# A change to a kernel

A Trainium2 kernel in Tile for eight cores. Each change is traced through the code before it is run; then its result is given, and at the end why.

## The reference

~~~python
import jax, jax.numpy as jnp
from jax import lax
import numpy as np
D_MODEL = 1024
BATCH = 1
SEQ = 128
DEPTH = 1
DEC_BATCH = 1
DEC_SEQ = 512
PAST_LEN = 128
GRID_W = 64
HEAD_DIM = 64
ATTN_DIM = D_MODEL // 2
N_HEADS = ATTN_DIM // HEAD_DIM
N_KV = 2
KV_GROUP = N_HEADS // N_KV
KV_DIM = N_KV * HEAD_DIM
CONV_DIM = D_MODEL - ATTN_DIM
CONV_WIDTH = 3
D_FF = -(-(8 * D_MODEL) // (3 * 256)) * 256
IN_DIM = ATTN_DIM + 2 * KV_DIM + 3 * CONV_DIM
ROT_PAIRS = HEAD_DIM // 4
ROPE_THETA = 10000.0
Q_BLOCK = 128
RMS_EPS = 1e-6
kernel_name = "hymba_diffusion_prefix_step"
def _rms(x, g):
    xf = x.astype(jnp.float32)
    y = xf * lax.rsqrt(jnp.mean(xf * xf, axis=-1, keepdims=True) + RMS_EPS)
    return (y * g.astype(jnp.float32)).astype(x.dtype)
def _axial_rope_tables(n_tokens, dtype):
    rows = n_tokens // GRID_W
    row = jnp.repeat(jnp.arange(rows, dtype=jnp.float32), GRID_W)
    col = jnp.tile(jnp.arange(GRID_W, dtype=jnp.float32), rows)
    inv = 1.0 / (ROPE_THETA ** (jnp.arange(ROT_PAIRS, dtype=jnp.float32) / ROT_PAIRS))
    ang = jnp.stack([row[:, None] * inv, col[:, None] * inv], axis=1)
    return jnp.cos(ang).astype(dtype), jnp.sin(ang).astype(dtype)
def _apply_rope(x, cos, sin):
    b, s, h, _ = x.shape
    xr = x.reshape(b, s, h, 2, 2, ROT_PAIRS)
    x1, x2 = xr[..., 0, :], xr[..., 1, :]
    c = cos[None, :, None]
    sn = sin[None, :, None]
    out = jnp.stack([x1 * c - x2 * sn, x1 * sn + x2 * c], axis=-2)
    return out.reshape(b, s, h, HEAD_DIM)
def _block_attention(q, k, v):
    b, s = q.shape[:2]
    nb = s // Q_BLOCK
    qb = q.reshape(b, nb, Q_BLOCK, N_KV, KV_GROUP, HEAD_DIM).transpose(1, 0, 2, 3, 4, 5)
    scale = HEAD_DIM ** -0.5
    def one_block(qblk):
        sc = jnp.einsum("bqkgd,btkd->bkgqt", qblk, k).astype(jnp.float32) * scale
        p = jax.nn.softmax(sc, axis=-1).astype(v.dtype)
        return jnp.einsum("bkgqt,btkd->bqkgd", p, v)
    out = lax.map(one_block, qb)
    return out.transpose(1, 0, 2, 3, 4, 5).reshape(b, s, ATTN_DIM)
def _short_conv(u, w):
    up = jnp.pad(u, ((0, 0), (1, 1), (0, 0)))
    return w[0] * up[:, :-2] + w[1] * up[:, 1:-1] + w[2] * up[:, 2:]
def _mixer(h, rope, ctx_k, ctx_v, w_in, q_norm, k_norm, conv_w, attn_out_norm, conv_out_norm, w_out):
    b, s, _ = h.shape
    proj = h @ w_in
    q, k, v, gb, gc, u = jnp.split(
        proj, np.cumsum([ATTN_DIM, KV_DIM, KV_DIM, CONV_DIM, CONV_DIM]).tolist(), axis=-1)
    q = _rms(q.reshape(b, s, N_HEADS, HEAD_DIM), q_norm)
    k = _rms(k.reshape(b, s, N_KV, HEAD_DIM), k_norm)
    v = v.reshape(b, s, N_KV, HEAD_DIM)
    if rope is None:
        attn = _block_attention(q, k, v)
    else:
        cos, sin = rope
        q_r = _apply_rope(q, cos, sin)
        k_r = _apply_rope(k, cos, sin)
        k_all = jnp.concatenate([ctx_k, k_r], axis=1)
        v_all = jnp.concatenate([ctx_v, v], axis=1)
        attn = _block_attention(q_r, k_all, v_all)
    y_conv = gb * _short_conv(gc * u, conv_w)
    merged = jnp.concatenate([_rms(attn, attn_out_norm), _rms(y_conv, conv_out_norm)], axis=-1)
    return merged @ w_out, k, v
def _layer(x, cond, rope, ctx_k, ctx_v, norm_mix, norm_ffn, w_ada, b_ada, w_in, q_norm, k_norm,
           conv_w, attn_out_norm, conv_out_norm, w_out, w_gate_up, w_down):
    mod = (jax.nn.silu(cond) @ w_ada + b_ada)[:, None, :]
    sh1, sc1, g1, sh2, sc2, g2 = jnp.split(mod, 6, axis=-1)
    h = _rms(x, norm_mix) * (1 + sc1) + sh1
    mix, k, v = _mixer(h, rope, ctx_k, ctx_v, w_in, q_norm, k_norm, conv_w,
                       attn_out_norm, conv_out_norm, w_out)
    x = x + g1 * mix
    h2 = _rms(x, norm_ffn) * (1 + sc2) + sh2
    gate, up = jnp.split(h2 @ w_gate_up, 2, axis=-1)
    x = x + g2 * ((jax.nn.silu(gate) * up) @ w_down)
    return x, k, v
def setup_float32(seed: int = 0) -> dict:
    key = jax.random.key(0)
    ks = jax.random.split(key, 20)
    f = jnp.float32
    nrm = lambda k, shape, s: jax.random.normal(k, shape, f) * s
    return {
        "x_prompt": nrm(ks[0], (BATCH, SEQ, D_MODEL), 1.0),
        "x_sample": nrm(ks[1], (DEC_BATCH, DEC_SEQ, D_MODEL), 1.0),
        "c": nrm(ks[2], (DEC_BATCH, D_MODEL), 1.0),
        "cache_k": nrm(ks[3], (DEC_BATCH, DEPTH, PAST_LEN, N_KV, HEAD_DIM), 1.0),
        "cache_v": nrm(ks[4], (DEC_BATCH, DEPTH, PAST_LEN, N_KV, HEAD_DIM), 1.0),
        "c_ctx": nrm(ks[5], (D_MODEL,), 1.0),
        "norm_mix": 1.0 + nrm(ks[6], (DEPTH, D_MODEL), 0.02),
        "norm_ffn": 1.0 + nrm(ks[7], (DEPTH, D_MODEL), 0.02),
        "w_ada": nrm(ks[8], (DEPTH, D_MODEL, 6 * D_MODEL), 0.5 * D_MODEL ** -0.5),
        "b_ada": nrm(ks[9], (DEPTH, 6 * D_MODEL), 0.02),
        "w_in": nrm(ks[10], (DEPTH, D_MODEL, IN_DIM), D_MODEL ** -0.5),
        "q_norm": 1.0 + nrm(ks[11], (DEPTH, HEAD_DIM), 0.02),
        "k_norm": 1.0 + nrm(ks[12], (DEPTH, HEAD_DIM), 0.02),
        "conv_w": nrm(ks[13], (DEPTH, CONV_WIDTH, CONV_DIM), CONV_WIDTH ** -0.5),
        "attn_out_norm": 1.0 + nrm(ks[14], (DEPTH, ATTN_DIM), 0.02),
        "conv_out_norm": 1.0 + nrm(ks[15], (DEPTH, CONV_DIM), 0.02),
        "w_out": nrm(ks[16], (DEPTH, D_MODEL, D_MODEL), D_MODEL ** -0.5),
        "w_gate_up": nrm(ks[17], (DEPTH, D_MODEL, 2 * D_FF), D_MODEL ** -0.5),
        "w_down": nrm(ks[18], (DEPTH, D_FF, D_MODEL), D_FF ** -0.5),
    }
def reference_float32(x_prompt, x_sample, c, cache_k, cache_v, c_ctx, norm_mix, norm_ffn, w_ada, b_ada,
              w_in, q_norm, k_norm, conv_w, attn_out_norm, conv_out_norm, w_out, w_gate_up, w_down):
    rope = _axial_rope_tables(x_sample.shape[1], x_sample.dtype)
    cond_ctx = c_ctx[None, :]
    xp = x_prompt
    xs = x_sample
    new_k, new_v = [], []
    for l in range(DEPTH):
        params = (norm_mix[l], norm_ffn[l], w_ada[l], b_ada[l], w_in[l], q_norm[l], k_norm[l],
                  conv_w[l], attn_out_norm[l], conv_out_norm[l], w_out[l], w_gate_up[l], w_down[l])
        xp, k_l, v_l = _layer(xp, cond_ctx, None, None, None, *params)
        new_k.append(k_l)
        new_v.append(v_l)
        xs, _, _ = _layer(xs, c, rope, cache_k[:, l], cache_v[:, l], *params)
    ctx_k = jnp.stack(new_k, axis=1)
    ctx_v = jnp.stack(new_v, axis=1)
    return (xp, xs, ctx_k, ctx_v)
_drawn_inputs = setup_float32
def setup_float32(seed=0):
    import zlib
    import numpy as np
    out = dict(_drawn_inputs(seed))
    spreads = {}
    factors = {'norm_mix': 2.856,
     'norm_ffn': 8.0,
     'q_norm': 8.0,
     'k_norm': 3.159,
     'attn_out_norm': 8.0,
     'conv_out_norm': 8.0}
    for name, (base, spread) in spreads.items():
        noise = np.random.default_rng([zlib.crc32(name.encode()), seed]).standard_normal(out[name].shape)
        drawn = base * np.exp(spread * noise) if base else spread * noise
        out[name] = __import__('jax').numpy.asarray(drawn.astype(out[name].dtype))
    for name, factor in factors.items():
        out[name] = (out[name] * factor).astype(out[name].dtype)
    return out
def setup_inputs():
    return {k: jnp.asarray(v).astype(jnp.bfloat16) for k, v in setup_float32(0).items()}
def reference(**inputs):
    out = reference_float32(**{k: v.astype(jnp.float32) for k, v in inputs.items()})
    return jax.tree.map(lambda v: v.astype(jnp.bfloat16), out)
~~~

## The kernel

This version passes the check below. Parts that the changes do not touch are left out, as marked.

~~~python
import numpy as np
import ml_dtypes
import concourse.bass as bass
from concourse import mybir
BF = mybir.dt.bfloat16
F32 = mybir.dt.float32
AF = mybir.ActivationFunctionType
OP = mybir.AluOpType
AX = mybir.AxisListType
EPS = 1e-6
R8 = ("core_a", "core_b", "hbm")
def input_shard_spec():
    return {
        "x_prompt": (None, R8, None),
        "c": (None, R8),
        "c_ctx": (R8,),
        "w_ada": (None, R8, None),
        "w_down": (None, R8, None),
        "conv_w": (None, None, R8),
        "cache_k": (None, None, None, "core_a", None),
        "cache_v": (None, None, None, "core_a", None),
    }
def _rope():
    inv = 1.0 / (10000.0 ** (np.arange(16, dtype=np.float32) / np.float32(16)))
    pos = np.arange(512)
    row = (pos // 64).astype(np.float32)
    col = (pos % 64).astype(np.float32)
    ang = np.stack([row[:, None] * inv, col[:, None] * inv], axis=1).astype(np.float32)
    c, s = np.cos(ang), np.sin(ang)
    C = np.stack([c, c], axis=2).reshape(4, 128, 64).transpose(1, 0, 2)
    S = np.stack([-s, s], axis=2).reshape(4, 128, 64).transpose(1, 0, 2)
    return np.ascontiguousarray(np.stack([C, S], axis=1)).reshape(128, 512).astype(np.float32)
ID, BD, ON, SEL = 0, 128, 256, 384
NCONST = SEL + 64
def _consts():
    t = np.zeros((128, NCONST), np.float32)
    t[:, ID:ID + 128] = np.eye(128)
    t[:64, BD:BD + 64] = 1.0 / 512
    t[64:, BD + 64:BD + 128] = 1.0 / 512
    t[:, ON:ON + 128] = 1.0 / 1024
    for g in range(2):
        for p in range(128):
            t[p, SEL + g * 32 + g * 16 + p % 16] = 1.0
    return t.astype(ml_dtypes.bfloat16)
FT = [(0, 128), (128, 128), (256, 96)]
GRP = [(0, 0, 16), (1, 16, 32), (1, 48, 32)]
def kernel(tc, ins, outs):
    nc = tc.nc
    V, A, P, T, SY = nc.vector, nc.scalar, nc.gpsimd, nc.tensor, nc.sync
    d_const = nc.inline_tensor(_consts(), name="cst")
    d_rope = nc.inline_tensor(_rope(), name="ropet")
    with tc.sbuf_pool(name="sb", bufs=1) as sb, tc.psum_pool(name="ps", bufs=1) as pp:
        def t_(shape, name, dt=BF, tag=None):
            return sb.tile(shape, dt, name=name, tag=tag or name)
        def ps(shape, bank, dt=F32):
            return pp.tile(shape, dt, name=f"ps{bank}", tag=f"b{bank}")
        m1a = t_([128, 8, 32], "m1a", F32)
        m2a = t_([128, 8, 64], "m2a", F32)
        mg = [t_([128, 8, w], f"mg{i}") for i, (_, _, w) in enumerate(GRP)]
        h2r = [t_([128, 8, 8, w], f"h2r{i}") for i, (_, _, w) in enumerate(GRP)]
        rv = [t_([128, w // 16, 1024], f"rv{i}") for i, (_, _, w) in enumerate(GRP)]
# ... lines 62 to 64 left out
        with tc.collective(replica_groups=[list(range(8))], shared_outs=[s[:] for s in shared],
                           sems=20) as cc, tc.manual_schedule():
            sems = list(cc.sems)
            def send(dst, src, **kw):
                s = sems.pop(0)
                n = cc.remote_dma_broadcast_einops(dst, src, remote_sem=s, **kw)
                return lambda: cc.wait_inc(s, n, acquire=[dst])
# ... lines 72 to 105 left out
            def loads_0():
                SY.dma_start(out=wqkv[:, :, 0, :], in_=win[:, :, bass.ds(pid * 64, 64)])
                SY.dma_start(out=wqkv[:, :, 1, :], in_=win[:, :, bass.ds(grp * 64 + 512, 64)])
            def loads_0b():
                SY.dma_start(out=wqkv[:, :, 2, :], in_=win[:, :, bass.ds(grp * 64 + 640, 64)])
                for t in range(3):
                    SY.dma_start(out=wc[:, :, t, :], in_=win[:, :, bass.ds(pid * 64 + (768 + 512 * t), 64)])
# ... lines 113 to 129 left out
            def loads_2():
                for t in range(2):
                    SY.dma_start(out=wgu[:, :, t, :], in_=wg_d[:, :, bass.ds(pid * 352 + 2816 * t, 352)])
            def loads_3():
                for f, (o, n) in enumerate(FT):
                    SY.dma_start(out=wd[0:n, f, :], in_=ins["w_down"][0, o:o + n, :])
# ... lines 136 to 140 left out
            ident = cst[:, ID:ID + 128]
            def keep_warm(n, bank):
                pt = ps([128, 512], bank)
                for _ in range(n):
                    T.matmul(pt[:], warm[:, 0:128], warm[:], start=True, stop=True)
            def rsqrt(out, src, tmp, scale=1.0):
                A.activation(tmp, src, AF.Ln, scale=scale, bias=eps[0:src.shape[0], :])
                A.activation(out, tmp, AF.Exp, scale=-0.5)
# ... lines 149 to 161 left out
            def ada_bias():
                pvt = ps([128, 56], 7, BF)
                T.transpose(pvt[:], vec[:], cst[0:56, ID:ID + 56])
                V.tensor_copy(vT[:], pvt[:])
                V.tensor_scalar(b8[:], vT[:, 0:48], 0.125, None, OP.mult)
                for o in (8, 32):
                    V.tensor_scalar(b8[:, o:o + 8], b8[:, o:o + 8], 0.125, None, OP.add)
            def ada_send(c0, n, recv, name, w, bank, gate=None):
                pt = ps([128, n, 4], bank)
                for j in range(n):
                    T.matmul(pt[:, j, :], w[:, j * 128:(j + 1) * 128], cs[:].rearrange("p a b -> p (a b)"), start=True, stop=True)
                if c0 == 0:
                    ada_bias()
                part = t_([128, n, 2], name + "p", F32)
                V.tensor_tensor(part[:], pt[:, :, 0:2], b8[:, c0:c0 + n].unsqueeze(2).to_broadcast([128, n, 2]), OP.add)
                V.tensor_tensor(part[:], pt[:, :, 2:4], part[:], OP.add)
                if gate is not None:
                    V.tensor_copy(gate, part[0:1, 0, 0:1])
                return send(recv[:], part[:].rearrange("p a b -> p (a b)"), repeat="R p c -> S p R c")
            def ada_recv(wait, n, recv, name):
                wait()
                m = t_([128, n, 2], name, F32)
                V.tensor_reduce(m[:].rearrange("p a b -> p (a b)"), recv[:].rearrange("p r c -> p c r"), AX.X, OP.add)
                return m
            loads_0()
            w1 = ada_send(0, 16, m1a, "m1", wa, 6, gate=wqkv[0:1, 0, 2, 0:1])
            loads_0b()
            ssx = t_([80, 1], "ssx", F32)
# ... lines 190 to 194 left out
            rsqrt(rx[:, 0:1], ssx[:], rx[:, 1:2], scale=1.0 / 1024)
            V.tensor_scalar(dgf[:], cst[0:80, ID:ID + 80], rx[:, 0:1], None, OP.mult)
            V.tensor_copy(dg[:, 0, :], dgf[:])
            V.tensor_tensor(dg[:, 1, :], dgf[:], dg[:, 0, :], OP.subtract)
            xtp = [ps([128, 2, 80], (6, 7, 3, 5)[q]) for q in range(4)]
            for k in range(8):
                for t in range(2):
                    T.matmul(xtp[k // 2][:, k % 2, :], xo[:, k * 128:(k + 1) * 128], dg[:, t, :], start=(t == 0), stop=(t == 1))
            xT = t_([128, 8, 80], "xT")
            pt = ps([128, 8, 80], 4, BF)
            for k in range(8):
                T.transpose(pt[:, k, :], xo[:, k * 128:(k + 1) * 128], cst[0:80, ID:ID + 80])
            keep_warm(9, 0)
            m1 = ada_recv(w1, 16, m1a, "m1")
            sh1 = m1[:, 0:8, :]
            a1 = t_([128, 8, 2], "a1", F32)
            V.tensor_tensor(a1[:], m1[:, 8:16, :], nm.unsqueeze(2).to_broadcast([128, 8, 2]), OP.mult)
            hown = t_([128, 8, 80], "hown")
            wx = []
            for q in range(2):
                for b in range(2):
                    for kk in range(2):
                        k = 4 * q + 2 * b + kk
                        src = xtp[2 * q + b][:, kk, :]
                        for c, sl in ((1, slice(16, 80)), (0, slice(0, 16))):
                            if b:
                                A.activation(hown[:, k, sl], src[:, sl], AF.Identity, bias=sh1[:, k, c:c + 1], scale=a1[:, k, c:c + 1])
                            else:
                                V.tensor_scalar(hown[:, k, sl], src[:, sl], a1[:, k, c:c + 1], sh1[:, k, c:c + 1], OP.mult, OP.add)
                wx.append(send(hX[q][:], hown[:, 4 * q:4 * q + 4, :], repeat="R p k t -> S p R k t"))
            V.tensor_copy(rtab[0:1, 0, 0, 0:1], hown[0:1, 7, 0:1])
            loads_1()
# ... lines 227 to 231 left out
            def relayout(k):
                q, kk = k // 4, k % 4
                A.copy(hP[:, k, :].rearrange("p (r u) -> p r u", r=8), hX[q][:, :, kk, 0:16])
                V.tensor_copy(hS[:, k, :].rearrange("p (g r u) -> p r g u", g=2, r=8),
                              hX[q][:, :, kk, 16:80].rearrange("p r (g u) -> p r g u", g=2))
# ... lines 237 to 247 left out
            def half(ap, h):
                r = ap.rearrange("p t (a h i) -> p t a h i", a=2, h=2)
                return r[:, :, :, h, :]
            for h in range(2):
                P.tensor_copy(half(gks[:], h), half(gkf[:], 1 - h))
            CT = t_([128, 4, 2, 64], "CT", F32)
            ST = t_([128, 4, 2, 64], "ST", F32)
# ... lines 255 to 257 left out
            pq = pp.tile([128, 4, 256], F32, name="pq", tag="b12")
            catT = [t_([128, 8, w], f"catT{i}") for i, (_, _, w) in enumerate(GRP)]
            def conv_z(n, gcs, u, name):
                z = t_([128, n + 2], name + "z", F32)
                V.memset(z[64:128, 0:1], 0.0)
                V.memset(z[64:128, n + 1:n + 2], 0.0)
                q = n // 2
                for h in range(2):
                    V.tensor_tensor(z[64:128, 1 + q * h:1 + q * h + q], gcs[64:128, q * h:q * h + q], u[64 * h:64 * h + 64, :], OP.mult)
                y = t_([128, n], name + "y", F32)
                A.activation(y[64:128, :], z[64:128, 1:n + 1], AF.Copy, scale=vT2[64:128, 17:18])
                return z, y
            def conv_y(zy, o, n, gb, dst):
                z, y = zy
                ys = y[64:128, o:o + n]
                V.scalar_tensor_tensor(ys, z[64:128, o:o + n], vT2[64:128, 16:17], ys, OP.mult, OP.add)
                V.scalar_tensor_tensor(ys, z[64:128, o + 2:o + n + 2], vT2[64:128, 18:19], ys, OP.mult, OP.add)
                V.tensor_tensor(dst[64:128], ys.rearrange("p (s u) -> p s u", s=8), gb.rearrange("p (s u) -> p s u", s=8), OP.mult)
# ... lines 276 to 308 left out
            pdum = ps([128, 512], 5)
            def dummy(n):
                for _ in range(n):
                    T.matmul(pdum[:], warm[:, 0:128], warm[:], start=True, stop=True)
# ... lines 313 to 317 left out
            kvo = t_([128, 2, 2, 64], "kvo")
            def rope1(a, sl):
                V.tensor_tensor(tcs[:, a, sl], pqv[:, sl, a, :], CT[:, sl, a, :], OP.mult)
                for h in range(2):
                    V.tensor_tensor(half(tss[:, a, sl], h), half(pqv[:, sl, a, :], 1 - h), half(ST[:, sl, a, :], h), OP.mult)
                V.tensor_tensor(tcs[:, a, sl], tcs[:, a, sl], tss[:, a, sl], OP.add)
            def rope2(a, sl):
                n = sl.stop - sl.start
                V.tensor_tensor(qkr[:, a, sl], tcs[:, a, sl], rr[:, 0, a, sl].unsqueeze(2).to_broadcast([128, n, 64]), OP.mult)
            lo, hi = slice(0, 2), slice(2, 4)
            gcs = t_([128, 512], "csg", F32)
            gps = t_([128, 128], "gps", F32)
            A.activation(sqs[:, :, 1, :], pqv[:, :, 1, :], AF.Square)
            V.tensor_tensor(tcs[:, 1], pqv[:, :, 1, :], CT[:, :, 1, :], OP.mult)
            V.tensor_reduce(ss[:, 1, :], sqs[:, :, 1, :], AX.X, OP.add)
            A.activation(sqs[:, :, 0, :], pqv[:, :, 0, :], AF.Square)
            rsqrt(rr[:, 0, 1], ss[:, 1], rr[:, 1, 1], scale=1.0 / 64)
            for h in range(2):
                V.tensor_tensor(half(tss[:, 1], h), half(pqv[:, :, 1, :], 1 - h), half(ST[:, :, 1, :], h), OP.mult)
            V.tensor_tensor(tcs[:, 1], tcs[:, 1], tss[:, 1], OP.add)
            A.copy(gcs[64:128, :], pcA[64:128, :])
            rope2(1, slice(0, 4))
            for j in range(4):
                T.transpose(pkt[:, j, :], qkr[:, 1, j, :], ident)
            V.tensor_reduce(ss[:, 0, :], sqs[:, :, 0, :], AX.X, OP.add)
            rsqrt(rr[:, 0, 0], ss[:, 0], rr[:, 1, 0], scale=1.0 / 64)
            A.copy(kTa[:, 0:5, :], pkt[:, 0:5, :])
            A.copy(vaug[:, 0:4, 0:64], pqv[:, :, 2, :])
            dummy(4)
            rope1(0, lo)
            rope2(0, lo)
            for j in range(2):
                T.transpose(pqt[:, j, :], qkr[:, 0, j, :], ident)
            A.copy(qTa[:, 0:2, :], pqt[:, 0:2, :])
            dummy(1)
            A.activation(sqp[:, 0:2, :].rearrange("p a b -> p (a b)"), pP[:, 0:128], AF.Square)
            rope1(0, hi)
            rope2(0, hi)
            V.tensor_reduce(ssp[:, 0:2], sqp[:, 0:2], AX.X, OP.add)
            A.copy(gps[64:128, :], pP[64:128, 192:320])
            rsqrt(rrp[:, 0, 0:2], ssp[:, 0:2], rrp[:, 1, 0:2], scale=1.0 / 64)
            sc = ps([128, 4, 128], 5)
            s01 = pp.tile([128, 2, 512], F32, name="s01", tag="b12")
            nmj = t_([128, 4, 2], "nmj", F32)
            nmx = t_([128, 5], "nmx")
            pTj = t_([128, 2, 5, 256], "pTj")
            rec = t_([64, 2, 2, 256], "rec", F32)
            s2 = ps([128, 512], 6)
            s3 = ps([128, 512], 7)
            sj = [s01[:, 0, :], s01[:, 1, :], s2[:], s3[:]]
            def scores(j):
                T.matmul(sj[j], qTa[:, j, :], kTa[:, 0:4, :].rearrange("p a b -> p (a b)"), start=True, stop=True)
                T.matmul(sc[:, j, :], qTa[:, j, :], kTa[:, 4, :], start=True, stop=True, skip_group_check=True)
            def maxes(j):
                V.tensor_reduce(nmj[:, j, 0:1], sj[j], AX.X, OP.max, negate=True)
                V.tensor_reduce(nmj[:, j, 1:2], sc[:, j, :], AX.X, OP.max, negate=True)
                V.tensor_tensor(nmx[:, j:j + 1], nmj[:, j, 0:1], nmj[:, j, 1:2], OP.min)
            def pass2(h, s4, sl, between=None):
                q2 = qTa[:, 2 * h:2 * h + 2, :].rearrange("p a b -> p (a b)")
                for b in (2, 0, 1):
                    ii = range(2 * b, min(2 * b + 2, 5))
                    for i in ii:
                        T.matmul(s4[i], kTa[:, i, :], q2, start=(i % 2 == 0), stop=False, skip_group_check=True)
                    for i in ii:
                        for j in range(2):
                            jj = 2 * h + j
                            T.matmul(s4[i][:, j * 128:(j + 1) * 128], nmx[:, jj:jj + 1].to_broadcast([128, 128]), ident,
                                     start=False, stop=True, skip_group_check=True)
                for q, (ap, i0, n) in enumerate(sl):
                    A.activation(pTj[:, h, i0:i0 + n, :], ap, AF.Exp)
                    if q == 0 and between is not None:
                        between(0, st0b[:, 1, :])
            def values_mm(h, po):
                for i in range(5):
                    T.matmul(po, vaug[:, i, :], pTj[:, h, i, :], start=(i == 0), stop=(i == 4), skip_group_check=True)
            def values_ln(h, po):
                A.activation(rec[:, h, 0, :], po[64:128], AF.Ln)
                A.activation(rec[:, h, 1, :], rec[:, h, 0, :], AF.Exp, scale=-1.0)
            def values_mul(h, po):
                V.tensor_tensor(catT[1 + h][0:64], po[0:64].rearrange("p (s u) -> p s u", s=8),
                                rec[:, h, 1, :].rearrange("p (s u) -> p s u", s=8), OP.mult)
            kvs = t_([128, 2, 64], "kvs", F32)
            scores(0)
            scores(1)
            for j in range(2, 4):
                T.transpose(pqt[:, j, :], qkr[:, 0, j, :], ident)
            for t in (1, 0):
                V.scalar_tensor_tensor(qkp[:, t, :], pP[:, t * 64:t * 64 + 64], rrp[:, 0, t:t + 1], gkf[:, t, :], OP.mult, OP.mult)
            T.transpose(pqv2[:], vec2[:], cst[0:19, ID:ID + 19])
            T.transpose(pkt[:, 5, :], qkp[:, 1, :], ident)
            T.transpose(pqt[:, 4, :], qkp[:, 0, :], ident)
            A.copy(qTa[:, 2:5, :], pqt[:, 2:5, :])
            A.copy(vT2[:], pqv2[:])
            A.copy(kTa[:, 5, :], pkt[:, 5, :])
            gpb = t_([64, 128], "gpb", F32)
            zc = conv_z(512, gcs, pU[:, 0:256], "cs")
            zp = conv_z(128, gps, pU[:, 256:320], "cp")
            maxes(0)
            maxes(1)
            A.copy(vaug[:, 5, 0:64], pP[:, 128:192])
            A.copy(gpb[:], pP[0:64, 192:320])
            A.copy(kvs[:].rearrange("p a b -> p (a b)"), pP[:, 320:448])
            scores(2)
            scores(3)
            pa = ps([128, 4, 128], 0)
            T.matmul(pa[:, 0, :], qTa[:, 4, :], kTa[:, 5, :], start=True, stop=True)
            for _ in range(12):
                T.matmul(pa[:, 3, :], warm[:, 0:128], warm[:, 0:128], start=True, stop=True, skip_group_check=True)
            st0 = pp.tile([128, 2, 512], F32, name="st0", tag="b12")
            st0b = ps([128, 2, 256], 4)
            hv = st0[:].rearrange("p a (b c) -> p (a b) c", b=2)
            pass2(0, [hv[:, i, :] for i in range(4)] + [st0b[:, 0, :]],
                  [(st0b[:, 0, :].unsqueeze(1), 4, 1), (hv[:, 0:2, :], 0, 2), (hv[:, 2:4, :], 2, 2)])
            maxes(2)
            maxes(3)
            w2 = ada_send(16, 32, m2a, "m2", wa2, 5)
            values_mm(0, st0b[:, 1, :])
            values_ln(0, st0b[:, 1, :])
            V.tensor_reduce(nmx[:, 4:5], pa[:, 0, :], AX.X, OP.max, negate=True)
            st1 = [ps([128, 2, 256], b) for b in (6, 7, 5)]
            pass2(1, [st1[i // 2][:, i % 2, :] for i in range(5)],
                  [(st1[2][:, 0:1, :], 4, 1), (st1[0][:], 0, 2), (st1[1][:], 2, 2)])
            conv_y(zc, 0, 256, pcA[0:64, 0:256], catT[1])
            values_mul(0, st0b[:, 1, :])
            wmg = [None] * 3
            wmg[1] = send(mg[1][:], catT[1][:], rearrange="R p S c -> S p R c")
            G2 = t_([128, 2, 1024], "G2", F32)
            xmb = t_([128, 8, 80], "xmb")
            dtile = {}
            def dense(i, out):
                c, o, w = GRP[i]
                m = mg[i]
                pda, pdb = [d[:, 0:5 * w].rearrange("p (n t) -> p n t", n=5) for d in dtile[i]]
                msq = t_([128, 8, w], f"msq{i}")
                A.activation(msq[:], m[:], AF.Square)
                mgg = t_([128, 8, w], f"mgg{i}")
                V.tensor_tensor(mgg[:], m[:], vT2[:, 8:16].unsqueeze(2).to_broadcast([128, 8, w]), OP.mult)
                for r in range(8):
                    T.matmul(pda[:, 4, :], cst[:, BD:BD + 128], msq[:, r, :], start=(r == 0), stop=(r == 7), skip_group_check=True)
                rr = t_([128, 4, w], f"rrd{i}", F32)
                rsqrt(rr[:, 0, :], pda[:, 4, :], rr[:, 1, :])
                mgs = t_([128, 8, w], f"mgs{i}")
                V.tensor_tensor(mgs[:], mgg[:], rr[:, 0, :].unsqueeze(1).to_broadcast([128, 8, w]), OP.mult)
                yield
                xm = t_([128, 8, w], f"xm{i}", F32)
                xsq = t_([128, 8, w], f"xsq{i}")
                xa = t_([128, 8, w], f"xa{i}", F32)
                for n2 in range(2):
                    sl = slice(n2 * 4, n2 * 4 + 4)
                    for n in range(4):
                        nn = n2 * 4 + n
                        for r in range(8):
                            T.matmul((pda, pdb)[n2][:, n, :], wo[:, r, nn * 128:(nn + 1) * 128], mgs[:, r, :], start=(r == 0), stop=(r == 7), skip_group_check=True)
                    yield
                for n2 in range(2):
                    sl = slice(n2 * 4, n2 * 4 + 4)
                    V.tensor_tensor(xm[:, sl, :], (pda, pdb)[n2][:, 0:4, :], m2[:, sl, c:c + 1].to_broadcast([128, 4, w]), OP.mult)
                    V.tensor_tensor(xm[:, sl, :], xm[:, sl, :], xT[:, sl, o:o + w], OP.add)
                    A.activation(xsq[:, sl, :], xm[:, sl, :], AF.Square)
                    V.tensor_tensor(xa[:, sl, :], xm[:, sl, :], a2[:, sl, c:c + 1].to_broadcast([128, 4, w]), OP.mult)
                yield
                for nn in range(8):
                    T.matmul(pdb[:, 4, :], cst[:, ON:ON + 128], xsq[:, nn, :], start=(nn == 0), stop=(nn == 7), skip_group_check=True)
                rsqrt(rr[:, 2, :], pdb[:, 4, :], rr[:, 3, :])
                V.tensor_tensor(xa[:], xa[:], rr[:, 2, :].unsqueeze(1).to_broadcast([128, 8, w]), OP.mult)
                h2 = t_([128, 8, w], f"h2{i}")
                V.tensor_tensor(h2[:], xa[:], m2[:, 8:16, c:c + 1].to_broadcast([128, 8, w]), OP.add)
                A.copy(xmb[:, :, o:o + w], xm[:])
                out.append(send(h2r[i][:], h2[:], repeat="R p k t -> S p R k t"))
                yield
            act = [t_([128, 3, w // 16, 8, 16], f"act{i}") for i, (_, _, w) in enumerate(GRP)]
            gu = {}
            def gate_up(i, f, pg, pu):
                _, _, w = GRP[i]
                fo, fm = FT[f]
                for (pt, t) in ((pg, 0), (pu, 1)):
                    for k in range(8):
                        T.matmul(pt[0:fm, :], wgu[:, k, t, fo:fo + fm], h2r[i][:, :, k, :], start=(k == 0), stop=(k == 7), skip_group_check=True)
            def glu(i, f, pg, pu):
                _, _, w = GRP[i]
                ng = w // 16
                fo, fm = FT[f]
                sg = sb.tile([128, 8 * w], F32, name="sg", tag=f"sg{i}", bufs=2)
                A.activation(sg[0:fm, :], pg[0:fm, :], AF.Silu)
                V.tensor_tensor(act[i][0:fm, f].rearrange("p g r u -> p r g u"),
                                pu[0:fm, :].rearrange("p (r g u) -> p r g u", r=8, g=ng),
                                sg[0:fm, :].rearrange("p (r g u) -> p r g u", r=8, g=ng), OP.mult)
            pdn = [t_([128, w // 16, 1024], f"pd{i}", tag=("pd0", "sh1", "pd2")[i]) for i, (_, _, w) in enumerate(GRP)]
            dring = [0]
            def down(i):
                c, _, w = GRP[i]
                for g in range(w // 16):
                    for n in range(2):
                        pt = ps([128, 512], (3, 4)[dring[0] % 2])
                        dring[0] += 1
                        for f, (fo, fm) in enumerate(FT):
                            T.matmul(pt[:], act[i][0:fm, f, g].rearrange("p r u -> p (r u)"), wd[0:fm, f, n * 512:(n + 1) * 512], start=(f == 0), stop=(f == 2))
                        V.tensor_tensor(pdn[i][:, g, n * 512:(n + 1) * 512], pt[:], G2[:, c, n * 512:(n + 1) * 512], OP.mult)
                return send(rv[i][:], pdn[i][:], rearrange="R (S u) g n -> S (R u) g n")
            gbase = [0, 32, 64]
            def final(i):
                c, o, w = GRP[i]
                ng = w // 16
                fo_t = t_([w, 1024], f"fo{i}")
                for n in range(2):
                    pt = ps([w, 512], (0, 4)[n])
                    for j in range(4):
                        T.matmul(pt[:, j * 128:(j + 1) * 128], xmb[:, n * 4 + j, o:o + w], ident, start=(j == 0), stop=False, skip_group_check=True)
                    for g in range(ng):
                        T.matmul(pt[:], cst[:, SEL + g * 32:SEL + g * 32 + w], rv[i][:, g, n * 512:(n + 1) * 512], start=False, stop=(g == ng - 1), skip_group_check=True)
                    A.copy(fo_t[:, n * 512:(n + 1) * 512], pt[:])
                b = gbase[i]
                return send(gall[b:b + w], fo_t[:], repeat="R p n -> S p R n")
            def store(i, wait):
                wait()
                if i == 0:
                    SY.dma_start(out=outs[0][0].rearrange("(r u) n -> u r n", u=16), in_=gall[0:16])
                else:
                    SY.dma_start(out=outs[1][0].rearrange("(h r v) n -> h v r n", h=2, r=8)[i - 1], in_=gall[32 * i:32 * i + 32])
            def g2rows(ci):
                for n in range(2):
                    pt = ps([128, 512], 6 + n)
                    for j in range(4):
                        T.matmul(pt[:, j * 128:(j + 1) * 128], g2b[:, n * 4 + j, ci:ci + 1].to_broadcast([128, 128]), ident, start=True, stop=True)
                    A.copy(G2[:, ci, n * 512:(n + 1) * 512], pt[:])
            wh = []
            dP, d0, d1 = dense(0, wh), dense(1, wh), dense(2, wh)
            def step(d, n=1):
                for _ in range(n):
                    next(d)
            m2 = ada_recv(w2, 32, m2a, "m2")
            wmg[1]()
            conv_y(zc, 256, 256, pcA[0:64, 256:512], catT[2])
            a2 = t_([128, 8, 2], "a2", F32)
            V.tensor_tensor(a2[:], m2[:, 16:24, :], nf.unsqueeze(2).to_broadcast([128, 8, 2]), OP.mult)
            g2b = t_([128, 8, 2], "g2b")
            V.tensor_copy(g2b[:], m2[:, 24:32, :])
            dtile[1] = [ps([128, 512], 4)[:], ps([128, 512], 3)[:]]
            step(d0)
            T.matmul(pa[:, 1, :], kTa[:, 5, :], qTa[:, 4, :], start=True, stop=False, skip_group_check=True)
            T.matmul(pa[:, 1, :], nmx[:, 4:5].to_broadcast([128, 128]), ident, start=False, stop=True, skip_group_check=True)
            pTp = t_([128, 128], "pTp")
            A.activation(pTp[:], pa[:, 1, :], AF.Exp)
            values_mm(1, st1[2][:, 1, :])
            values_ln(1, st1[2][:, 1, :])
            T.matmul(pa[:, 2, :], vaug[:, 5, :], pTp[:], start=True, stop=True, skip_group_check=True)
            recp = t_([64, 2, 128], "recp", F32)
            A.activation(recp[:, 0, :], pa[64:128, 2, :], AF.Ln)
            A.activation(recp[:, 1, :], recp[:, 0, :], AF.Exp, scale=-1.0)
            step(d0)
            step(d0)
            values_mul(1, st1[2][:, 1, :])
            wmg[2] = send(mg[2][:], catT[2][:], rearrange="R p S c -> S p R c")
            conv_y(zp, 0, 128, gpb[:], catT[0])
            V.tensor_tensor(catT[0][0:64], pa[0:64, 2, :].rearrange("p (s u) -> p s u", s=8),
                            recp[:, 1, :].rearrange("p (s u) -> p s u", s=8), OP.mult)
            wmg[0] = send(mg[0][:], catT[0][:], rearrange="R p S c -> S p R c")
            for q in (2, 0):
                wmg[q]()
            step(d0)
            pb12 = pp.tile([128, 2, 512], F32, name="pb12", tag="b12")
            dtile[0] = [pb12[:, 0, :], pb12[:, 1, :]]
            step(d0)
            g2rows(1)
            g2rows(0)
            dtile[2] = [ps([128, 512], 6)[:], ps([128, 512], 7)[:]]
            step(d1, 3)
            step(dP, 1)
            step(d1, 1)
            step(dP, 2)
            step(d1, 1)
            step(dP, 1)
            wh[0]()
            gb = {}
            for f in range(3):
                gb[f] = ps([128, 2, 256], (5, 0, 4)[f])
            gate_up(1, 0, gb[0][:, 0, :], gb[0][:, 1, :])
            step(dP, 1)
            for f in range(1, 3):
                gate_up(1, f, gb[f][:, 0, :], gb[f][:, 1, :])
            A.activation(sqp[:, 2, :], kvs[:, 0, :], AF.Square)
            V.tensor_reduce(ssp[:, 2:3], sqp[:, 2, :], AX.X, OP.add)
            rsqrt(rrp[:, 0, 2:3], ssp[:, 2:3], rrp[:, 1, 2:3], scale=1.0 / 64)
            V.scalar_tensor_tensor(kvo[:, 0, 1, :], kvs[:, 0, :], rrp[:, 0, 2:3], gkf[:, 1, :], OP.mult, OP.mult)
            V.tensor_copy(kvo[:, 1, 1, :], kvs[:, 1, :])
            V.tensor_copy(kvo[:, 0, 0, :], qkp[:, 1, :])
            V.tensor_copy(kvo[:, 1, 0, :], vaug[:, 5, 0:64])
            for t in range(2):
                SY.dma_start(out=outs[2 + t][0, 0], in_=kvo[:, t])
            for f in range(3):
                glu(1, f, gb[f][:, 0, :], gb[f][:, 1, :])
            gpp = pp.tile([128, 2, 512], F32, name="gpp", tag="b12")
            gp3 = [gpp[:, 0, 0:256], gpp[:, 1, 0:256], ps([128, 256], 3)[:]]
            wh[1]()
            wh[2]()
            for f in range(3):
                gate_up(0, f, gp3[f][:, 0:128], gp3[f][:, 128:256])
                glu(0, f, gp3[f][:, 0:128], gp3[f][:, 128:256])
            wr1 = down(1)
            wr0 = down(0)
            for f in range(3):
                gb[f] = ps([128, 2, 256], (5, 6, 7)[f])
                gate_up(2, f, gb[f][:, 0, :], gb[f][:, 1, :])
                glu(2, f, gb[f][:, 0, :], gb[f][:, 1, :])
                if f == 1:
                    wr1()
                    wg1 = final(1)
            wr0()
            wg0 = final(0)
            store(1, wg1)
            c, o, w = GRP[2]
            fo_t = t_([w, 1024], "fo2")
            pf = pp.tile([128, 2, 512], F32, name="pf", tag="b12")
            CH = ((0, 512), (512, 256), (768, 256))
            wr = []
            fin = []
            for q, (n0, nn) in enumerate(CH):
                for g in range(2):
                    pt = ps([128, 512], (3, 4)[g])
                    for f, (fo, fm) in enumerate(FT):
                        T.matmul(pt[:, 0:nn], act[2][0:fm, f, g].rearrange("p r u -> p (r u)"), wd[0:fm, f, n0:n0 + nn], start=(f == 0), stop=(f == 2))
                    V.tensor_tensor(pdn[2][:, g, n0:n0 + nn], pt[:, 0:nn], G2[:, c, n0:n0 + nn], OP.mult)
                wr.append(send(rv[2][:, :, n0:n0 + nn], pdn[2][:, :, n0:n0 + nn], rearrange="R (S u) g n -> S (R u) g n"))
                if q == 0:
                    store(0, wg0)
            wg = []
            for q, (n0, nn) in enumerate(CH):
                wr[q]()
                b, c0 = n0 // 512, n0 % 512
                for j in range(nn // 128):
                    T.matmul(pf[0:w, b, c0 + j * 128:c0 + (j + 1) * 128], xmb[:, n0 // 128 + j, o:o + w], ident, start=(j == 0 and c0 == 0), stop=False, skip_group_check=True)
                for g in range(2):
                    T.matmul(pf[0:w, b, c0:c0 + nn], cst[:, SEL + g * 32:SEL + g * 32 + w], rv[2][:, g, n0:n0 + nn], start=False, stop=(g == 1), skip_group_check=True)
                (A.copy if q == 1 else V.tensor_copy)(fo_t[:, n0:n0 + nn], pf[0:w, b, c0:c0 + nn])
                wg.append(send(gall[64:96, :, n0:n0 + nn], fo_t[:, n0:n0 + nn], repeat="R p n -> S p R n"))
            for q, (n0, nn) in enumerate(CH):
                wg[q]()
                SY.dma_start(out=outs[1][0].rearrange("(h r v) n -> h v r n", h=2, r=8)[1][:, :, n0:n0 + nn],
                             in_=gall[64:96, :, n0:n0 + nn])
~~~

## The check

Each version is built for the chip and then run in the instruction-level simulator with its race detector on. The run must end, and the outputs must be finite and agree with the reference within bounds. A version can fail by a data race, a semaphore race, a deadlock, NaN or inf, wrong values, a read of memory that it has not written, or a refusal by the build. The simulator fills memory that was never written with NaN and refuses most reads of bytes that still belong to an earlier tile. Tile gives a tile its slot at its first write; tiles of one tag take their slots in the order in which the code first writes them, while other ready work may be reordered; a deadlock over slots is found when the kernel is built. The race detector takes semaphore waits and drains, with what follows from them, as order. Queue order serves between TensorE's matmuls and transposes, except in the row-tile case below; on another engine it does not order a compute instruction's write after an earlier compute instruction's read, whatever the distance. It also counts as data races, when nothing orders them, two engines on one PSUM bank and 32-partition quadrant, reads included; two matmuls from different row tiles of one tiling mode into one bank and quadrant; and two Pool instructions in which different Q7 cores both read or both write the same 16 partitions, the cores being counted from each operand's start partition. A wait on an engine's compute instruction covers its earlier compute instructions. Most reads of SBUF or PSUM bytes last written under another tensor's name are refused, padding included.

## Change 1, to the kernel above

~~~diff
--- before.py
+++ after.py
@@ -204,7 +204,7 @@
             pt = ps([128, 8, 80], 4, BF)
             for k in range(8):
                 T.transpose(pt[:, k, :], xo[:, k * 128:(k + 1) * 128], cst[0:80, ID:ID + 80])
-            keep_warm(9, 0)
+            keep_warm(7, 0)
             m1 = ada_recv(w1, 16, m1a, "m1")
             sh1 = m1[:, 0:8, :]
             a1 = t_([128, 8, 2], "a1", F32)
@@ -336,29 +336,34 @@
                 V.tensor_tensor(half(tss[:, 1], h), half(pqv[:, :, 1, :], 1 - h), half(ST[:, :, 1, :], h), OP.mult)
             V.tensor_tensor(tcs[:, 1], tcs[:, 1], tss[:, 1], OP.add)
             A.copy(gcs[64:128, :], pcA[64:128, :])
+            A.copy(vaug[:, 0:4, 0:64], pqv[:, :, 2, :])
             rope2(1, slice(0, 4))
             for j in range(4):
                 T.transpose(pkt[:, j, :], qkr[:, 1, j, :], ident)
             V.tensor_reduce(ss[:, 0, :], sqs[:, :, 0, :], AX.X, OP.add)
             rsqrt(rr[:, 0, 0], ss[:, 0], rr[:, 1, 0], scale=1.0 / 64)
             A.copy(kTa[:, 0:5, :], pkt[:, 0:5, :])
-            A.copy(vaug[:, 0:4, 0:64], pqv[:, :, 2, :])
-            dummy(4)
+            for j in range(32):
+                T.matmul(pdum[:, j * 4:j * 4 + 4], wa2[:, j * 128:(j + 1) * 128], cs[:].rearrange("p a b -> p (a b)"), start=True, stop=True)
             rope1(0, lo)
             rope2(0, lo)
             for j in range(2):
                 T.transpose(pqt[:, j, :], qkr[:, 0, j, :], ident)
             A.copy(qTa[:, 0:2, :], pqt[:, 0:2, :])
-            dummy(1)
             A.activation(sqp[:, 0:2, :].rearrange("p a b -> p (a b)"), pP[:, 0:128], AF.Square)
             rope1(0, hi)
             rope2(0, hi)
+            part2 = t_([128, 32, 2], "m2p", F32)
+            pd4 = pdum[:, 0:128].rearrange("p (n c) -> p n c", c=4)
+            V.tensor_tensor(part2[:], pd4[:, :, 0:2], b8[:, 16:48].unsqueeze(2).to_broadcast([128, 32, 2]), OP.add)
+            V.tensor_tensor(part2[:], pd4[:, :, 2:4], part2[:], OP.add)
+            w2 = send(m2a[:], part2[:].rearrange("p a b -> p (a b)"), repeat="R p c -> S p R c")
             V.tensor_reduce(ssp[:, 0:2], sqp[:, 0:2], AX.X, OP.add)
             A.copy(gps[64:128, :], pP[64:128, 192:320])
             rsqrt(rrp[:, 0, 0:2], ssp[:, 0:2], rrp[:, 1, 0:2], scale=1.0 / 64)
             sc = ps([128, 4, 128], 5)
             s01 = pp.tile([128, 2, 512], F32, name="s01", tag="b12")
-            nmj = t_([128, 4, 2], "nmj", F32)
+            nmj = t_([128, 2, 4], "nmj", F32)
             nmx = t_([128, 5], "nmx")
             pTj = t_([128, 2, 5, 256], "pTj")
             rec = t_([64, 2, 2, 256], "rec", F32)
@@ -367,11 +372,14 @@
             sj = [s01[:, 0, :], s01[:, 1, :], s2[:], s3[:]]
             def scores(j):
                 T.matmul(sj[j], qTa[:, j, :], kTa[:, 0:4, :].rearrange("p a b -> p (a b)"), start=True, stop=True)
+            def scores_c(j):
                 T.matmul(sc[:, j, :], qTa[:, j, :], kTa[:, 4, :], start=True, stop=True, skip_group_check=True)
-            def maxes(j):
-                V.tensor_reduce(nmj[:, j, 0:1], sj[j], AX.X, OP.max, negate=True)
-                V.tensor_reduce(nmj[:, j, 1:2], sc[:, j, :], AX.X, OP.max, negate=True)
-                V.tensor_tensor(nmx[:, j:j + 1], nmj[:, j, 0:1], nmj[:, j, 1:2], OP.min)
+            def max_s(j):
+                V.tensor_reduce(nmj[:, 0, j:j + 1], sj[j], AX.X, OP.max, negate=True)
+            def max_c(h):
+                sl = slice(2 * h, 2 * h + 2)
+                V.tensor_reduce(nmj[:, 1, sl], sc[:, sl, :], AX.X, OP.max, negate=True)
+                V.tensor_tensor(nmx[:, sl], nmj[:, 0, sl], nmj[:, 1, sl], OP.min)
             def pass2(h, s4, sl, between=None):
                 q2 = qTa[:, 2 * h:2 * h + 2, :].rearrange("p a b -> p (a b)")
                 for b in (2, 0, 1):
@@ -398,7 +406,9 @@
                                 rec[:, h, 1, :].rearrange("p (s u) -> p s u", s=8), OP.mult)
             kvs = t_([128, 2, 64], "kvs", F32)
             scores(0)
+            scores_c(0)
             scores(1)
+            scores_c(1)
             for j in range(2, 4):
                 T.transpose(pqt[:, j, :], qkr[:, 0, j, :], ident)
             for t in (1, 0):
@@ -412,8 +422,9 @@
             gpb = t_([64, 128], "gpb", F32)
             zc = conv_z(512, gcs, pU[:, 0:256], "cs")
             zp = conv_z(128, gps, pU[:, 256:320], "cp")
-            maxes(0)
-            maxes(1)
+            max_s(0)
+            max_s(1)
+            max_c(0)
             A.copy(vaug[:, 5, 0:64], pP[:, 128:192])
             A.copy(gpb[:], pP[0:64, 192:320])
             A.copy(kvs[:].rearrange("p a b -> p (a b)"), pP[:, 320:448])
@@ -421,16 +432,18 @@
             scores(3)
             pa = ps([128, 4, 128], 0)
             T.matmul(pa[:, 0, :], qTa[:, 4, :], kTa[:, 5, :], start=True, stop=True)
-            for _ in range(12):
+            for _ in range(8):
                 T.matmul(pa[:, 3, :], warm[:, 0:128], warm[:, 0:128], start=True, stop=True, skip_group_check=True)
             st0 = pp.tile([128, 2, 512], F32, name="st0", tag="b12")
             st0b = ps([128, 2, 256], 4)
             hv = st0[:].rearrange("p a (b c) -> p (a b) c", b=2)
             pass2(0, [hv[:, i, :] for i in range(4)] + [st0b[:, 0, :]],
                   [(st0b[:, 0, :].unsqueeze(1), 4, 1), (hv[:, 0:2, :], 0, 2), (hv[:, 2:4, :], 2, 2)])
-            maxes(2)
-            maxes(3)
-            w2 = ada_send(16, 32, m2a, "m2", wa2, 5)
+            max_s(2)
+            max_s(3)
+            scores_c(2)
+            scores_c(3)
+            max_c(1)
             values_mm(0, st0b[:, 1, :])
             values_ln(0, st0b[:, 1, :])
             V.tensor_reduce(nmx[:, 4:5], pa[:, 0, :], AX.X, OP.max, negate=True)
@@ -438,6 +451,13 @@
             pass2(1, [st1[i // 2][:, i % 2, :] for i in range(5)],
                   [(st1[2][:, 0:1, :], 4, 1), (st1[0][:], 0, 2), (st1[1][:], 2, 2)])
             conv_y(zc, 0, 256, pcA[0:64, 0:256], catT[1])
+            conv_y(zp, 0, 128, gpb[:], catT[0])
+            m2 = ada_recv(w2, 32, m2a, "m2")
+            a2 = t_([128, 8, 2], "a2", F32)
+            V.tensor_tensor(a2[:], m2[:, 16:24, :], nf.unsqueeze(2).to_broadcast([128, 8, 2]), OP.mult)
+            g2b = t_([128, 8, 2], "g2b")
+            V.tensor_copy(g2b[:], m2[:, 24:32, :])
+            conv_y(zc, 256, 256, pcA[0:64, 256:512], catT[2])
             values_mul(0, st0b[:, 1, :])
             wmg = [None] * 3
             wmg[1] = send(mg[1][:], catT[1][:], rearrange="R p S c -> S p R c")
@@ -508,7 +528,7 @@
                 c, _, w = GRP[i]
                 for g in range(w // 16):
                     for n in range(2):
-                        pt = ps([128, 512], (3, 4)[dring[0] % 2])
+                        pt = ps([128, 512], (5, 0, 4, 3)[dring[0] % 4])
                         dring[0] += 1
                         for f, (fo, fm) in enumerate(FT):
                             T.matmul(pt[:], act[i][0:fm, f, g].rearrange("p r u -> p (r u)"), wd[0:fm, f, n * 512:(n + 1) * 512], start=(f == 0), stop=(f == 2))
@@ -520,7 +540,7 @@
                 ng = w // 16
                 fo_t = t_([w, 1024], f"fo{i}")
                 for n in range(2):
-                    pt = ps([w, 512], (0, 4)[n])
+                    pt = ps([w, 512], (0, 5)[n])
                     for j in range(4):
                         T.matmul(pt[:, j * 128:(j + 1) * 128], xmb[:, n * 4 + j, o:o + w], ident, start=(j == 0), stop=False, skip_group_check=True)
                     for g in range(ng):
@@ -535,23 +555,17 @@
                 else:
                     SY.dma_start(out=outs[1][0].rearrange("(h r v) n -> h v r n", h=2, r=8)[i - 1], in_=gall[32 * i:32 * i + 32])
             def g2rows(ci):
+                pt = pp.tile([128, 2, 512], F32, name="pg2", tag="b12")
                 for n in range(2):
-                    pt = ps([128, 512], 6 + n)
                     for j in range(4):
-                        T.matmul(pt[:, j * 128:(j + 1) * 128], g2b[:, n * 4 + j, ci:ci + 1].to_broadcast([128, 128]), ident, start=True, stop=True)
-                    A.copy(G2[:, ci, n * 512:(n + 1) * 512], pt[:])
+                        T.matmul(pt[:, n, j * 128:(j + 1) * 128], g2b[:, n * 4 + j, ci:ci + 1].to_broadcast([128, 128]), ident, start=True, stop=True)
+                (A.copy if ci else V.tensor_copy)(G2[:, ci, :], pt[:].rearrange("p a b -> p (a b)"))
             wh = []
             dP, d0, d1 = dense(0, wh), dense(1, wh), dense(2, wh)
             def step(d, n=1):
                 for _ in range(n):
                     next(d)
-            m2 = ada_recv(w2, 32, m2a, "m2")
             wmg[1]()
-            conv_y(zc, 256, 256, pcA[0:64, 256:512], catT[2])
-            a2 = t_([128, 8, 2], "a2", F32)
-            V.tensor_tensor(a2[:], m2[:, 16:24, :], nf.unsqueeze(2).to_broadcast([128, 8, 2]), OP.mult)
-            g2b = t_([128, 8, 2], "g2b")
-            V.tensor_copy(g2b[:], m2[:, 24:32, :])
             dtile[1] = [ps([128, 512], 4)[:], ps([128, 512], 3)[:]]
             step(d0)
             T.matmul(pa[:, 1, :], kTa[:, 5, :], qTa[:, 4, :], start=True, stop=False, skip_group_check=True)
@@ -568,33 +582,30 @@
             step(d0)
             values_mul(1, st1[2][:, 1, :])
             wmg[2] = send(mg[2][:], catT[2][:], rearrange="R p S c -> S p R c")
-            conv_y(zp, 0, 128, gpb[:], catT[0])
             V.tensor_tensor(catT[0][0:64], pa[0:64, 2, :].rearrange("p (s u) -> p s u", s=8),
                             recp[:, 1, :].rearrange("p (s u) -> p s u", s=8), OP.mult)
             wmg[0] = send(mg[0][:], catT[0][:], rearrange="R p S c -> S p R c")
             for q in (2, 0):
                 wmg[q]()
             step(d0)
+            dtile[2] = [ps([128, 512], 6)[:], ps([128, 512], 7)[:]]
+            step(d0)
+            step(d1, 1)
+            step(d1, 2)
             pb12 = pp.tile([128, 2, 512], F32, name="pb12", tag="b12")
             dtile[0] = [pb12[:, 0, :], pb12[:, 1, :]]
-            step(d0)
-            g2rows(1)
-            g2rows(0)
-            dtile[2] = [ps([128, 512], 6)[:], ps([128, 512], 7)[:]]
-            step(d1, 3)
+            step(d1, 1)
             step(dP, 1)
             step(d1, 1)
-            step(dP, 2)
-            step(d1, 1)
-            step(dP, 1)
             wh[0]()
             gb = {}
             for f in range(3):
                 gb[f] = ps([128, 2, 256], (5, 0, 4)[f])
             gate_up(1, 0, gb[0][:, 0, :], gb[0][:, 1, :])
+            step(dP, 3)
+            gate_up(1, 1, gb[1][:, 0, :], gb[1][:, 1, :])
             step(dP, 1)
-            for f in range(1, 3):
-                gate_up(1, f, gb[f][:, 0, :], gb[f][:, 1, :])
+            gate_up(1, 2, gb[2][:, 0, :], gb[2][:, 1, :])
             A.activation(sqp[:, 2, :], kvs[:, 0, :], AF.Square)
             V.tensor_reduce(ssp[:, 2:3], sqp[:, 2, :], AX.X, OP.add)
             rsqrt(rrp[:, 0, 2:3], ssp[:, 2:3], rrp[:, 1, 2:3], scale=1.0 / 64)
@@ -606,19 +617,22 @@
                 SY.dma_start(out=outs[2 + t][0, 0], in_=kvo[:, t])
             for f in range(3):
                 glu(1, f, gb[f][:, 0, :], gb[f][:, 1, :])
-            gpp = pp.tile([128, 2, 512], F32, name="gpp", tag="b12")
-            gp3 = [gpp[:, 0, 0:256], gpp[:, 1, 0:256], ps([128, 256], 3)[:]]
             wh[1]()
             wh[2]()
+            gp3 = [ps([128, 256], (3, 6, 7)[f])[:] for f in range(3)]
             for f in range(3):
                 gate_up(0, f, gp3[f][:, 0:128], gp3[f][:, 128:256])
+                if f == 0:
+                    g2rows(1)
+                    g2rows(0)
                 glu(0, f, gp3[f][:, 0:128], gp3[f][:, 128:256])
             wr1 = down(1)
             wr0 = down(0)
+            g3 = pp.tile([128, 2, 512], F32, name="g3", tag="b12")
+            gp = [ps([128, 2, 256], 6), ps([128, 2, 256], 7), g3[:, 0, :].rearrange("p (a b) -> p a b", a=2)]
             for f in range(3):
-                gb[f] = ps([128, 2, 256], (5, 6, 7)[f])
-                gate_up(2, f, gb[f][:, 0, :], gb[f][:, 1, :])
-                glu(2, f, gb[f][:, 0, :], gb[f][:, 1, :])
+                gate_up(2, f, gp[f][:, 0, :], gp[f][:, 1, :])
+                glu(2, f, gp[f][:, 0, :], gp[f][:, 1, :])
                 if f == 1:
                     wr1()
                     wg1 = final(1)
@@ -627,7 +641,7 @@
             store(1, wg1)
             c, o, w = GRP[2]
             fo_t = t_([w, 1024], "fo2")
-            pf = pp.tile([128, 2, 512], F32, name="pf", tag="b12")
+            pf = [ps([w, 512], b) for b in (6, 7, 5)]
             CH = ((0, 512), (512, 256), (768, 256))
             wr = []
             fin = []
@@ -643,12 +657,11 @@
             wg = []
             for q, (n0, nn) in enumerate(CH):
                 wr[q]()
-                b, c0 = n0 // 512, n0 % 512
                 for j in range(nn // 128):
-                    T.matmul(pf[0:w, b, c0 + j * 128:c0 + (j + 1) * 128], xmb[:, n0 // 128 + j, o:o + w], ident, start=(j == 0 and c0 == 0), stop=False, skip_group_check=True)
+                    T.matmul(pf[q][:, j * 128:(j + 1) * 128], xmb[:, n0 // 128 + j, o:o + w], ident, start=(j == 0), stop=False, skip_group_check=True)
                 for g in range(2):
-                    T.matmul(pf[0:w, b, c0:c0 + nn], cst[:, SEL + g * 32:SEL + g * 32 + w], rv[2][:, g, n0:n0 + nn], start=False, stop=(g == 1), skip_group_check=True)
-                (A.copy if q == 1 else V.tensor_copy)(fo_t[:, n0:n0 + nn], pf[0:w, b, c0:c0 + nn])
+                    T.matmul(pf[q][:, 0:nn], cst[:, SEL + g * 32:SEL + g * 32 + w], rv[2][:, g, n0:n0 + nn], start=False, stop=(g == 1), skip_group_check=True)
+                (A.copy if q != 1 else V.tensor_copy)(fo_t[:, n0:n0 + nn], pf[q][:, 0:nn])
                 wg.append(send(gall[64:96, :, n0:n0 + nn], fo_t[:, n0:n0 + nn], repeat="R p n -> S p R n"))
             for q, (n0, nn) in enumerate(CH):
                 wg[q]()
~~~

### Trace

1. The diff, in order.
- `keep_warm(7, 0)`: bank 0, fewer warm matmuls.
- The `vaug[:, 0:4, 0:64]` copy moves ahead of `rope2(1, ...)`; it reads `pqv` (tag b12).
- `dummy(4)` and `dummy(1)` go; 32 `wa2`×`cs` matmuls go into `pdum` (b5). `part2` (tag m2p) and the `m2a` send move up.
- `nmj` becomes [128,2,4]. `scores` and `maxes` are split into `scores_c`, `max_s` and `max_c`; the `sc` writes for j=2,3 come after `pass2(0)`.
- 8 warm matmuls instead of 12 into `pa[:, 3, :]`.
- `conv_y(zp)`, `ada_recv(w2)`, `a2`, `g2b` and the second `conv_y(zc)` move before `values_mul(0)`.
- `down` rotates banks 5,0,4,3; `final` uses 0,5; `g2rows` uses a two-bank b12 tile and runs later.
- The `step` order, and the banks of `gp3`, `gp` and `pf`, change.

2. The new ada block. The loop writes `pdum[:, j*4:j*4+4]`: j=0 gives columns 0:4, j=15 gives 60:64, j=31 gives 124:128, and the stationary slice reaches `wa2[:, 3968:4096]`. Each has `start=True`. Does a later start destroy earlier columns? The Trainium skill's PSUM page says `first_mm` clears has_written bits of the bank and not its data; every column gets one matmul, so all 128 survive. `pd4` is [128,32,4], and `b8[:, 16:48]` gives 32 values, as `ada_send(16, 32, ...)` used. Each add has one PSUM input and one SBUF input, which that page allows.

3. Are `wa2`, `cs` and `b8` written by now? `b8` comes from `ada_bias` in the first `ada_send`, which also reads `cs`. The `wa2` load is in left-out lines, but the last of those ends at 317 and no printed load call follows. The old read of `wa2` lay later, so its writer is at or before 317, ahead of the new loop. Tile adds the wait.

4. Bank 5 order: `pdum`, `sc`, `st1[2]`, `gb[0]`, then `down`. `pdum` is read last by the second `part2` add, written before `scores_c(0)`. `sc` is read last by `max_c(1)`, before `pass2(1)` first writes `st1[2]`. Can `pdum` keep its slot past `sc`'s first write? No `dummy` call is printed any more, and none can follow line 317 unseen. The slot passes on.

5. Scores. `max_s(0)` and `max_s(1)` fill `nmj[:, 0, 0:2]`; `max_c(0)` reduces `sc[:, 0:2, :]` to two columns of `nmj[:, 1, 0:2]` and takes the min into `nmx[:, 0:2]`. All precede `pass2(0)`, which reads nmx columns 0 and 1. Then `max_s(2)`, `max_s(3)`, `scores_c(2)`, `scores_c(3)` and `max_c(1)` fill columns 2:4 before `pass2(1)`. Is `sc` written by TensorE while VectorE reads the bank? They are the same tile, and Tile serialises same-bank pairs of two engines. TensorE runs `scores_c(2)` after `pass2(0)`, which waits on `max_c(0)`; no wait points back. `s01` is read by `max_s(0)` and `max_s(1)` before `st0` takes b12, and `s2`, `s3` before `st1[0]`, `st1[1]`.

6. The vaug copy. It reads `pqv` after the projections that the Square activations already consumed. It writes the same cells as before, and `pq` is last read by `rope1(0, hi)`, ahead of `s01`. Harmless.

7. The moved VectorE work. `conv_y(zp)` needs `zp`, `vT2` and `gpb`; all are written before `pass2(0)`. It writes `catT[0][64:128]`, while the attention half goes to `[0:64]` later. `conv_y(zc, 256, ...)` still reads `pcA` before any `dtile`. Its last multiply takes inputs at partitions 64 and 0: for `gpb` both are SBUF, so the VectorE page's two-quadrant hang is in question, now with new neighbours. Tile makes the later instructions that can hang wait, since none of this is in a `tile_critical`.

8. Could the earlier `ada_recv(w2)` hang across cores? Each core issues its `m2a` send in the new block, before any wait on it, and that send depends on no later receive. All cores pop semaphores in the same order. Sends: 1+2+1+3+3+2+2+3+3 = 20, matching `sems=20`. The wait precedes the `wmg[1]` send, but nothing in w2 depends on `wmg[1]`. No cycle.

9. Generators: `dense` has five yields. d0: 1,1,1,1,1 = 5. d1: 1,2,1,1 = 5. dP: 1,3,1 = 5. Does `wh` keep its indices? d0's fifth step appends h2r[1], d1's fifth h2r[2], and dP's fifth, after `gate_up(1, 1)`, h2r[0]. `wh[0]()` precedes `gate_up(1, 0)`; `wh[1]()` and `wh[2]()` precede `gate_up(0, ...)`. `m2` and `a2` are assigned before d0's fourth step. `dtile[2]` and `dtile[0]` are set before the first steps of d1 and dP.

10. Later banks.
- b12: `st0`, `pb12`, `pg2`, `pg2`, `g3`. dP's fifth step reads `pb12` last, before `g2rows(1)`; each `pg2` is copied out before the next.
- Bank 6: `st1[0]`, `dtile[2]`, `gp3[1]`, `gp[0]`, `pf[0]`; bank 7 likewise. d1 ends before `gate_up(0, 1)`; `glu(0, f)` reads before `gp`; `glu(2, 0)` and `glu(2, 1)` read before `pf`.
- Bank 3: `dtile[1]`, `gp3[0]`, `down`'s fourth, then the CH loop. Bank 4: `dtile[1]`, `gb[2]`, `down`'s third, CH.
- Bank 0: `pa`, `gb[1]`, `down`, `final`. `pa` is read last for `catT[0]`, before `gb[1]`.
- Bank 5 end: `gb[0]`, `down(1)`, `down(0)`, `final(1)`, `final(0)`, `pf[2]`.
`down(1)` has four trips, 5,0,4,3; `down(0)` takes 5 and 0. Every earlier tile is read before its successor's first write.

11. `g2rows`: eight matmuls fill two banks, then one copy takes 1024 columns. Is a read over two banks legal? The advanced-details page says TRN2 allows reading several PSUM banks in one instruction. G2 rows 1 and 0 are written before `down(1)` reads G2.

12. `pf[q]`: q=0 has j=0..3 with start at j=0; later j land on cleared bits and overwrite, then the SEL matmuls add. q=1 and q=2 have two j each, in banks of their own, with a start. Columns 0:256 match `fo_t[:, n0:n0+256]`. In q=2, `xmb` block is 6+j: right.

13. Weighing. The riskiest new access is the `part2` read of `pdum` with the slot passing to `sc`; it closes on `scores_c(0)` coming after the send. No fault found; residual doubt lies in the unseen tags of the left-out lines. A pass is expected.

Verdict before the run: it passes the check (chance of passing: 88 in 100).

### Result

The version passed the check.

## Why change 1 passed

A near version gave wrong values:

~~~text
AssertionError: relative error 9.992066e-01 > 2e-2
assert 0.9992065665819757 < 0.02
~~~

From that version to this one:

~~~diff
--- before.py
+++ after.py
@@ -351,5 +351,4 @@
                 T.transpose(pqt[:, j, :], qkr[:, 0, j, :], ident)
             A.copy(qTa[:, 0:2, :], pqt[:, 0:2, :])
-            dummy(1)
             A.activation(sqp[:, 0:2, :].rearrange("p a b -> p (a b)"), pP[:, 0:128], AF.Square)
             rope1(0, hi)
~~~

The easiest place to break is the life of `pdum`. The change turns a scratch bank, into which `dummy` throws warming products, into the holder of 128 real columns, from the 32 `wa2` matmuls until the second `part2` add. Within that span this version writes nothing else to `pdum`: the `dummy(4)` line is replaced and the `dummy(1)` line is gone.

The near version keeps `dummy(1)` after the `wa2` loop and before `part2`. Its `T.matmul(pdum[:], warm[:, 0:128], warm[:], start=True, stop=True)` covers all 512 columns. The Trainium skill's PSUM page decides the case: a start matmul clears the bank's bits and overwrites the elements it names. Tile orders that write between the sums and the read, so no race is reported; `part2` then adds `b8` to warming products. Every core sends such a part, and `m2` loses both gates and the second shift and scale. The run ended finite, with `relative error 9.992066e-01 > 2e-2`. The message names no tensor, but `dummy(1)` is the only differing line.

In the kernel before the change the same call was harmless, since nothing read `pdum` and the sums lived in `ada_send`'s own `pt`. Among the 32 matmuls themselves, each start clears only bits, so earlier columns keep their data.

On a chip. No chip run of this version is shown, and a pass in the simulator leaves that open.

The trace in hindsight. The forecast was right. Steps 2 and 4 together carry it: step 2 recounts the columns (j=31 ends at 128) and shows that later starts leave earlier data, and step 4 notes "No `dummy` call is printed any more". Step 4 uses that only for the slot passing to `sc`; the overwriting of the sums before `part2`, the danger the near version shows, is never asked. The 20 sends and five yields per generator recount correctly. Step 3 leans on the left-out load of `wa2`, and step 13 leaves doubt over unseen tags; the pass settles both for the simulator.

To carry over. When a scratch PSUM tile that warming matmuls write is given real results, check every remaining warming call between the producing matmuls and the read: a start matmul over the whole tile replaces the results, and ordered accesses raise no race.
